# A change to a kernel

A Trainium2 kernel in raw Bass. Each change is traced through the code before it is run; then its result is given, and at the end why.

## The inputs

From the reference program:

~~~python
D_MODEL = 2048
BATCH = 1
SEQ = 256
DEPTH = 1
MIX_WIDTH = D_MODEL // 2
N_BRANCHES = 3
EPS = 1e-6
CHUNK = 128
GM_WIDTH = MIX_WIDTH
GM_GROUP_CH = 128
GM_GROUPS = GM_WIDTH // GM_GROUP_CH
S5_WIDTH = MIX_WIDTH
S5_GROUP_CH = 16
S5_GROUPS = S5_WIDTH // S5_GROUP_CH
S5_STATE = 64
DT_MIN = 1e-3
DT_MAX = 1e-1
SB_WIDTH = MIX_WIDTH
SB_HEAD_DIM = 128
SB_HEADS = SB_WIDTH // SB_HEAD_DIM
SB_BLOCK = 128
PROJ_COLS = 2 * GM_WIDTH + S5_WIDTH + 3 * SB_WIDTH + N_BRANCHES * D_MODEL
D_FF = 4 * D_MODEL
CHUNK_2 = 64
D_A = 768
K_A = 31
POOL_WINDOWS = (2, 4, 8, 16)
N_POOL_GROUPS = 4
POOL_GROUP = 128
D_B = N_POOL_GROUPS * POOL_GROUP
D_C = 768
K_C = 3
D_IN = 2 * D_A + D_B + 3 * D_C
N_BRANCH = 3
D_FF_2 = 4 * D_MODEL
_first_inputs = second_inputs
_narrow_inputs = second_inputs
_drawn_inputs = setup_inputs
def setup_inputs(seed=0):
    out = dict(first_inputs(seed))
    for name, value in second_inputs(seed + 1).items():
        if name != "x":
            out[name + "_2"] = value
    return out
def setup_inputs(seed=0):
    import zlib
    import numpy as np
    out = dict(_drawn_inputs(seed))
    spreads = {}
    factors = {'gm_norm_g': 3.339,
     's5_lambda_re': 64.0,
     's5_lambda_im': 30.184,
     's5_log_dt': 30.168,
     's5_b_re': 42.136,
     's5_b_im': 42.216,
     's5_c_re': 41.984,
     's5_c_im': 41.72,
     's5_b_glu': 29.852}
    for name, (base, spread) in spreads.items():
        noise = np.random.default_rng([zlib.crc32(name.encode()), seed]).standard_normal(out[name].shape)
        drawn = base * np.exp(spread * noise) if base else spread * noise
        out[name] = __import__('jax').numpy.asarray(drawn.astype(out[name].dtype))
    for name, factor in factors.items():
        out[name] = (out[name] * factor).astype(out[name].dtype)
    return out
~~~

## The kernel

This version passes the check below. Parts that the changes do not touch are left out, as marked.

~~~python
from contextlib import ExitStack
import numpy as np
import concourse.bass as bass
from concourse import mybir
F32 = mybir.dt.float32
F32R = mybir.dt.float32r
ALU = mybir.AluOpType
ACT = mybir.ActivationFunctionType
P = 128
D = 2048
L = 256
EPS = 1e-6
# ... lines 13 to 36 left out
def build(nc, a, out):
    ctx = ExitStack()
    def sem(name):
        return ctx.enter_context(nc.semaphore(name))
    def sb(name, shape, dt=F32, to=ctx):
        n = int(np.prod(shape[1:]))
        whole = -(-n // 32) * 32
        t = to.enter_context(nc.sbuf_tensor(name, [P, whole], dt))
        names = "abc"[:len(shape) - 1]
        return t[:, 0:n].rearrange(f"p ({' '.join(names)}) -> p {' '.join(names)}", **dict(zip(names, shape[1:])))
# ... lines 47 to 52 left out
    def block(name, w, nk, c0, n=512):
# ... lines 54 to 100 left out
    for b, (w, nk, c0, n) in enumerate(plan):
# ... lines 102 to 111 left out
    GN = {g: n for n, g in enumerate(GATES)}
    raw = [sem(f"raw{i}_landed") for i in range(NRAW)]
    hi, lo, mm = sem("unit_hi"), sem("unit_lo"), sem("unit_matmul")
    acc = [sem(f"acc{i}_evicted") for i in range(2)]
    full = [sem(f"tb{i}_full") for i in range(4)]
    free = [sem(f"tb{i}_free") for i in range(4)]
    ld = {n: sem("ld_" + n) for n in ("vec", "s5p", "cst", "s5b", "s5bt", "gmg", "gw", "s5c", "dw", "bgl", "x", "fg", "bglu2", "pm",
                                      "wgrp", "fg2")}
    ld_xt = [sem(f"ld_xt{k}") for k in range(8)]
    ld_x0 = [sem(f"ld_x0_{k}") for k in range(8)]
    ld_gb = [sem(f"ld_gate_bias{i}") for i in range(2)]
    stored = sem("stored")
    ld_w0, ld_x_first, first_hi, first_lo, zeroed, warmed = (sem(n) for n in ("ld_first_tile", "ld_first_input", "first_tile_hi", "first_tile_lo", "zeroed", "table_warmed"))
    x_hi, x_lo = sem("x_hi"), sem("x_lo")
    ya_hi = sem("ya_hi")
    put_hi, put_lo = sem("placed_hi"), sem("placed_lo")
    squared, rooted, root_sqrt = sem("squared"), sem("root_vector"), sem("root_sqrt")
    par_v, par_a = sem("s5_par_vector"), sem("s5_par_scalar")
    gx_done, powers, c_done, ws_done = sem("gain_x2"), sem("s5_powers"), sem("s5_c"), sem("gm_tril")
    ca_done, ab_done = sem("s5_ca"), sem("s5_ab")
    scan, ug_done = sem("s5_scan"), sem("s5_gelu")
# ... lines 133 to 138 stand in the diff
    za_sig, ua_prod, pads = sem("glu2_sigmoid"), sem("glu2_product"), sem("pads")
    ca_tap, bn, bn_sqrt, ln_done, lg_sig, va_done = (sem("ca_" + n) for n in ("tap", "stats", "sqrt", "norm", "sigmoid", "silu"))
    zc_prod, cc_tap, vc_done = sem("cc_product"), sem("cc_tap"), sem("cc_out")
    pool_hi = sem("pool_hi")
    x5_done, y_out, y_out_a = sem("final_gain"), sem("final_out"), sem("final_out_scalar")
    last_half, fin_x, fin_root, fin_sqrt = (sem("final_" + n) for n in ("half_multiplied", "residual", "root", "sqrt"))
    X = sb("X", [P, 2, D])
# ... lines 146 to 149 left out
    pre = ExitStack()
    BS = sb("BS", [P, 2, 1024], to=pre)
    ABT = sb("ABT", [P, 2, 8, P], to=pre)
    pre.close()
    YAH, YAL = sb("YAH", [P, 8, L], F32R), sb("YAL", [P, 8, L], F32R)
    CST = sb("CST", [P, 5 * P])
# ... lines 156 to 162 left out
    IDENT, TRI, ONES = CST[:, 0:P], CST[:, P:2 * P], CST[:, 2 * P:3 * P]
    AFTER, BOUND = CST[:, 3 * P:4 * P], CST[:, 4 * P:5 * P]
# ... lines 165 to 173 left out
    TOT, RS = [stat(2) for _ in range(7)], [stat(2) for _ in range(7)]
    R_X0, R_V, R_1, R_2, R_3, R_4, R_5 = range(7)
    SQUARED = (8, 12, 20, 28, 36, 44, 52)
    WIDTH = (D, 1024, D, D, D, D, D)
    R23 = stat(2)
    gain_x2 = stat(16)
    BNS, MV, LRS = [stat(12) for _ in range(2)], [stat(2) for _ in range(2)], [stat(1) for _ in range(2)]
    def rooted_at(r):
        return 3 * r + 3
    one = ExitStack()
    UT = sb("UT", [P, 8, L], to=one)
    GR = sb("GR", [P, 4096], to=one)
    s5 = ExitStack()
    CT = sb("CT", [P, 2, 1024], to=s5)
    CA_ = sb("CAK", [P, 2, 1024], to=s5)
    SS = sb("SS", [P, 2, 32, P], to=s5)
    AP = sb("AP", [P, 3, 32, 8], to=s5)
    A1 = sb("A1", [P, 2, 32], to=s5)
# ... lines 192 to 202 stand in the diff
    UG = [GR[:, 3072:4096].rearrange("p (a n) -> p a n", a=2), X[:, 1, 0:1024].rearrange("p (a n) -> p a n", a=2)]
    SGA = GR[:, :].rearrange("p (a n) -> p a n", a=2)
    pool = SS[:, :, :, :].rearrange("p a j t -> p (a j t)")
    XS = pool[:, 0:4096].rearrange("p (a n) -> p a n", a=2)
# ... lines 207 to 211 left out
    HW = 384
    SCAN = 3 * 29
    ZSb, SPb = QKV[:, 0, 0:4 * HW], QKV[:, 1, 0:4 * HW]
    ABZ = [pool[:, 4096 + 1024 * i:5120 + 1024 * i] for i in range(4)]
    CTV, CAV = ([t[:, i, :].rearrange("p (j c) -> p j c", c=32) for i in range(2)] for t in (CT, CA_))
    m1 = ExitStack()
    YB, HB, XB, HT, YT = {}, {}, {}, {}, {}
# ... lines 219 to 223 left out
    FG = sb("FG", [P, D], F32, m1)
    m1.close()
    two = ExitStack()
    MG = sb("MG", [P, 2, D], to=two)
    ZA = MG[:, :, :].rearrange("p a n -> p (a n)")[:, 0:3072].rearrange("p (a n) -> p a n", a=2)
    ZB = MG[:, :, :].rearrange("p a n -> p (a n)")[:, 3072:4096].rearrange("p (a n) -> p a n", a=2)
    ZCb = sb("ZCb", [P, 2 * 2304], to=two)
    ZC = ZCb[:, :].rearrange("p (a n) -> p a n", a=2)
    SG2 = ZCb[:, 0:2 * D].rearrange("p (a n) -> p a n", a=2)
    UA = sb("UA", [P, 6, 30 + L], to=two)
    CA = sb("CA", [P, 6, L], to=two)
    VT = sb("VT", [P, 2, 768], to=two)
    PC = sb("PC", [P, 6, 2 + L], to=two)
    GBT = sb("GBT", [P, 6, L], to=two)
    PM = sb("PM", [P, 4, 2, L], to=two)
    PT = sb("PT", [P, 4, L], to=two)
    WG = sb("WG", [P, 4, P], to=two)
    WGC = sb("WGC", [P, 6, L], to=two)
    two.close()
    BG = VT[:, :, :].rearrange("p a n -> p (a n)")
    m2 = ExitStack()
    FG2 = sb("FG2", [P, D], F32, m2)
# ... lines 246 to 250 left out
    m2.close()
    TBU, used = {}, [0] * 4
    def banks(task, n, of):
        for i in range(n):
            b = of[i % len(of)]
            used[b] += 1
            TBU[task, i] = (b, used[b])
    banks("ab", 4, (0, 1, 2, 3))
    banks("ut", 4, (0, 1, 2, 3))
    for r in range(4):
        banks(("bu", r), 4, (0, 1, 2, 3))
    banks("k0", 1, (0,))
    banks("gm0", 4, (2, 3))
# ... lines 264 to 271 stand in the diff
        banks(("at_o", hg), 2, (0, 1))
    banks("ua", 3, (0, 1))
    for task, n in (("gbt", 3), ("pc", 3), ("pm", 2), ("wg", 2)):
        banks(task, n, (2, 3))
    banks("ca", 4, (0, 1))
    banks("lg", 3, (0, 1))
    YA0 = {"gm0": 0, "gm1": 2, ("at_o", 0): 4, ("at_o", 1): 6}
# ... lines 279 to 284 left out
    TN = {name: n for n, name in enumerate(TURNS)}
    TBUF = [("1" if n < TN["m2", 0] else "2", n % 2) for n in range(len(TURNS))]
    TURNED_AT = {}
    PUT0 = {"gt": 0, "yb": 4, "yc2": 8, "ya2": 11}
    before, behind = [[] for _ in range(NU + 1)], [[] for _ in range(NU + 1)]
    HN = {(tag, j, b): 16 * n + 2 * j + b for n, tag in enumerate("12") for j in range(8) for b in range(2)}
    def at(task, unit, steps=1, pace=1.0):
        for i in range(steps):
            behind[unit + int(i / pace)].append(task)
# ... lines 294 to 304 left out
    at("ab", 22, 2)
    at("s5_out", 23, 6)
    at("ut", 25)
# ... lines 308 to 310 left out
    at("k0", 36)
# ... lines 312 to 316 left out
    for name in ("v", "u", "glu"):
        for c in range(2):
            at(("ev", name), last(name, c))
    for c in range(6):
        at(("ev", "qkv"), max(last("qkv", c), 128))
    at("gm_tril", 32)
    at("v_norm", 32, 3)
    at("gm0", 41, 4)
# ... lines 325 to 338 stand in the diff
        at_front(("gate", g), last(g, c) + shut)
        at_front(("sigm", g), last(g, c) + shut + 1)
    for br in ("ba", "bc", "bb", "b2b", "b2c", "b2a"):
# ... lines 342 to 391 left out
    def evicted(e, *name):
        b = B[name]
        e.wait_ge(acc[b % 2], b // 2 + 1)
    def multiplied(e, *name):
        e.wait_ge(mm, last(*name) + 1)
    def filled(e, *use):
        b, n = TBU[use]
        e.wait_ge(full[b], n)
        return TB[b]
    def emptied(e, *use):
        b, n = TBU[use]
        e.wait_ge(free[b], n)
    def freed(ins, *use):
        ins.then_inc(free[TBU[use][0]], 1)
# ... lines 406 to 423 left out
    def _(e):
# ... lines 425 to 428 left out
        early.append((CST[:, :], a["cst"], ld["cst"]))
# ... lines 430 to 435 left out
        for u in range(NU):
            if 0 < u < len(early):
                dst, src, landed = early[u]
                e.dma_start(dst, src).then_inc(landed, 16)
            for n, (g, c) in enumerate(GATES):
                if u == first(g, c) + 6:
                    if n >= 2:
                        evicted(e, *GATES[n - 2])
# ... lines 444 to 446 left out
            if u == 132:
                for k in range(4):
                    emptied(e, ("y", k), 0)
                e.dma_start(BGL[:, :], row(a["s5_b_glu"][0], 1024)).then_inc(ld["bgl"], 16)
# ... lines 451 to 453 left out
            if u == first("h1", 0, 0) + 10:
                e.wait_ge(mgv, 8)
                e.dma_start(FG, row(a["final_g"], D)).then_inc(ld["fg"], 16)
# ... lines 457 to 461 left out
                e.dma_start(PM[:, :, :, :], a["pmat"]).then_inc(ld["pm"], 16)
                e.dma_start(WG[:, :, :], a["w_pool_grp_2"][0].rearrange("g c d -> c g d")).then_inc(ld["wgrp"], 16)
            if u == first("h2", 0, 0) + 10:
# ... lines 465 to 470 stand in the diff
                    if tn >= 2:
                        e.wait_ge(turn_lo, 2 * tn - 2)
                    tag, q = TBUF[tn]
# ... lines 474 to 477 left out
            w, nk, c0, n = plan[b]
            if u >= NRAW:
                e.wait_ge(lo, u - NRAW + 1)
            if u == 0:
                e.dma_start(RAW[0][:, 0, :], w[0:P, c0:c0 + n]).then_inc(ld_w0, 16)
                e.dma_start(RAW[0][:, 1, :], w[P:2 * P, c0:c0 + n]).then_inc(raw[0], 16)
                continue
            e.dma_start(RAW[u % NRAW][:, :, 0:n], w[2 * i * P:(2 * i + 2) * P, c0:c0 + n].rearrange("(t p) n -> p t n", p=P)
                        ).then_inc(raw[u % NRAW], 16)
        for half in range(2):
# ... lines 488 to 494 left out
    def _(e):
        def bank(*use):
            b, n = TBU[use]
            if n > 1:
                e.wait_ge(free[b], n - 1)
            return TB[b], full[b]
        def transposes(t, src, n=2):
            for m in range(n):
                for half in range(2):
                    ins = e.transpose(t[:, m * L + half * P:m * L + half * P + P], src(m, half), IDENT)
            return ins
        def operands(b, i):
# ... lines 507 to 514 left out
            if kind in ("glu", "bb", "b2c", "b2a") and name[1] == 0:
                e.wait_ge(put_lo, PUT0[{"glu": "gt", "bb": "yb", "b2c": "yc2", "b2a": "ya2"}[kind]] + i + 1)
# ... lines 517 to 545 left out
        def products(u, x, half):
            b, i = units[u]
            w, nk, c0, n = plan[b]
# ... lines 549 to 576 left out
        def ut():
# ... lines 578 to 580 left out
            for k in range(4):
                t, done = bank("ut", k)
                transposes(t, lambda m, half: XIN[:, half, (2 * k + m) * P:(2 * k + m) * P + P]).then_inc(done, 1)
            yield
        def ab():
            e.wait_ge(ab_done, 2)
            e.wait_ge(ld["cst"], 16)
            for k in range(4):
                t, done = bank("ab", k)
# ... lines 590 to 592 left out
                ins.then_inc(done, 1)
                if k % 2:
                    yield
        def s5_bu(r):
# ... lines 597 to 601 left out
            to = [bank(("bu", r), i) for i in range(4)]
            for qq in range(2):
                q = 2 * r + qq
                for ri in range(2):
                    for k in range(2):
                        for i in range(4):
# ... lines 608 to 610 left out
                            if qq and ri and k:
                                ins.then_inc(to[i][1], 1)
            yield
        def k0():
            e.wait_ge(c_done, 6)
            t, done = bank("k0", 0)
# ... lines 617 to 622 left out
            ins.then_inc(done, 1)
            yield
        def s5_y(n):
# ... lines 626 to 629 left out
            t, done = bank(("y", n), 0)
            for m in range(2):
                q = 2 * n + m
                ue = UT[:, q, :].rearrange("p (c i k) -> p k i c", i=8, k=2)[:, 0]
# ... lines 634 to 648 left out
            ins.then_inc(done, 1)
            yield
        def gm(c):
            for half in range(2):
                if half == 0:
                    e.wait_ge(vn_done, 2)
                    e.wait_ge(ws_done, 1)
                t, done = bank(f"gm{c}", half)
                for g in range(4):
                    ins = e.matmul(t[:, g * P:g * P + P], WS[:, 4 * c + g, :], VG[:, half, (4 * c + g) * P:(4 * c + g) * P + P],
                                   start=True, stop=True)
                ins.then_inc(done, 1)
                yield
            for k in range(2):
                if k == 0:
                    emptied(e, f"gm{c}", 1)
# ... lines 665 to 705 stand in the diff
                for m in range(2):
                    hh = 2 * hp + m
                    vc = D + (4 * hg + hh) * P
                    w = ZSb[:, hh * HW:hh * HW + HW]
                    e.matmul(t[:, m * L:m * L + P], QKV[:, 0, vc:vc + P], w[:, 0:P], start=True, stop=True)
                    e.matmul(t[:, m * L + P:m * L + L], QKV[:, 0, vc:vc + P], w[:, P:L], start=True, stop=False)
                    ins = e.matmul(t[:, m * L + P:m * L + L], QKV[:, 1, vc:vc + P], w[:, L:HW], start=False, stop=True)
                ins.then_inc(done, 1)
            yield
        def plain_turn(task, src, ready):
            for k in range(3):
                if k == 0:
                    ready()
                t, done = bank(task, k)
                transposes(t, lambda m, half: src[:, half, (2 * k + m) * P:(2 * k + m) * P + P]).then_inc(done, 1)
                yield
        def conv_back():
            e.wait_ge(ca_tap, 31 * 6)
            for half in range(2):
                for q, (c0, n) in enumerate(((0, 4), (4, 2))):
                    t, done = bank("ca", 2 * half + q)
                    for m in range(n):
                        ins = e.transpose(t[:, m * P:m * P + P], CA[:, c0 + m, half * P:half * P + P], IDENT)
                    ins.then_inc(done, 1)
                yield
        def pool_means():
            evicted(e, "zb", 0)
            e.wait_ge(ld["pm"], 16)
            for g in range(0, 4, 2):
                t, done = bank("pm", g // 2)
# ... lines 736 to 739 left out
                ins.then_inc(done, 1)
                yield
        def pool_groups():
            emptied(e, "pm", 0)
            emptied(e, "pm", 1)
            e.wait_ge(ld["wgrp"], 16)
            for g in range(0, 4, 2):
                t, done = bank("wg", g // 2)
                for m in range(2):
# ... lines 749 to 755 stand in the diff
                 "gbt": lambda: plain_turn("gbt", ZC, lambda: evicted(e, "zc", 1)),
                 "pc": lambda: plain_turn("pc", ZC[:, :, 768:1536], lambda: e.wait_ge(zc_prod, 1)),
                 "pm": pool_means, "wg": pool_groups}
        for n in range(4):
            tasks["bu", n] = lambda n=n: s5_bu(n)
            tasks["y", n] = lambda n=n: s5_y(n)
# ... lines 762 to 768 stand in the diff
        e.dma_start(XST[:, 0, :], a["x_t"][0:P, :]).then_inc(ld_x_first, 16)
        e.dma_start(VEC[:, :], a["vecs"]).then_inc(ld["vec"], 16)
        e.dma_start(XST[:, 1, :], a["x_t"][P:2 * P, :]).then_inc(ld_xt[0], 16)
        e.wait_ge(zeroed, 1)
        e.activation(UT[:, 1, 0:1], UT[:, 0, 0:1], ACT.Copy).then_inc(warmed, 1)
        def cut(u):
# ... lines 775 to 779 left out
            e.activation(WH[u % NSPL][:, :, 0:n], RAW[u % NRAW][:, :, 0:n], ACT.Copy).then_inc(hi, 1)
        def stream(u, front):
            if u == 0:
                front()
                e.wait_ge(ld_w0, 16)
                e.activation(WH[0][:, 0, :], RAW[0][:, 0, :], ACT.Copy).then_inc(first_hi, 1)
                front()
                e.wait_ge(raw[0], 16)
                e.activation(WH[0][:, 1, :], RAW[0][:, 1, :], ACT.Copy).then_inc(hi, 1)
# ... lines 789 to 796 left out
        def squares(src, r, c):
            for half in range(2):
# ... lines 799 to 801 left out
                e.activation(JK[:, :], src[:, half, 512 * c:512 * c + 512], ACT.Square, accum_out=SUMS[r][:, half, c:c + 1]
# ... lines 803 to 806 left out
        def pair(t, n=2):
            return t[:, 0:n * L].rearrange("p (m t) -> p m t", m=n)
        def x_split():
            e.wait_ge(ld["vec"], 16)
            for k in range(16):
# ... lines 812 to 815 left out
                e.activation(XTH[:, k, :], XST[:, k, :], ACT.Copy, scale=VEC[:, V_N1 + k:V_N1 + k + 1]).then_inc(x_hi, 1)
# ... lines 817 to 864 left out
        def ab():
# ... lines 866 to 871 left out
        def ut():
# ... lines 873 to 882 left out
        def s5_bu(r):
            for i in range(4):
                t = filled(e, ("bu", r), i)
                dst = SS[:, :, :, :].rearrange("p a (q i) n -> p q i a n", i=4)[:, 2 * r:2 * r + 2, i]
                freed(e.activation(dst, t[:, :].rearrange("p (q a n) -> p q a n", q=2, a=2), ACT.Copy), ("bu", r), i)
            yield
        def k0():
            e.wait_ge(squared, SQUARED[R_V])
            t = filled(e, "k0", 0)
            freed(e.activation(K0, t[:, 0:256].rearrange("p (q c) -> p q c", q=8), ACT.Copy), "k0", 0)
            yield
        def gm_turn(c):
            yield
            yield
            for k in range(2):
                t = filled(e, f"gm{c}", 2 + k)
                kk = 4 * c + 2 * k
                e.activation(YAH[:, kk:kk + 2, :], pair(t), ACT.Copy).then_inc(ya_hi, 1)
                yield
        def place(task, src, n):
            for k in range(0, n, 2):
                e.activation(YAH[:, k:k + 2, :], src[:, k:k + 2, :], ACT.Copy).then_inc(put_hi, 1)
                yield
        def s5_gelu():
            for n in range(4):
                emptied(e, ("y", n), 0)
            e.activation(UT[:, :, :], UT[:, :, :], ACT.Gelu_apprx_tanh).then_inc(ug_done, 1)
            yield
        def gt():
            e.wait_ge(ug_done, 1)
            multiplied(e, "ba", 3)
            yield from place("gt", UT, 8)
        def glu_out():
            for c in range(2):
                sg = SG[:, :, 512 * c:512 * c + 512]
# ... lines 918 to 929 stand in the diff
            for hh in range(4):
                t = filled(e, ("at_z", hg), hh)
                freed(e.activation(ZSb[:, hh * HW:hh * HW + HW], t[:, 0:HW], ACT.Copy, scale=128.0 ** -0.5), ("at_z", hg), hh)
            yield
        def at_soft(hg):
            emptied(e, ("at_z", hg), 3)
            e.activation(SPb, ZSb, ACT.Abs).then_inc(at_s, 1)
            yield
            e.wait_ge(at_s, 3 * hg + 1)
# ... lines 939 to 944 stand in the diff
            e.activation(ZSb, ZSb, ACT.Exp).then_inc(at_e, 1)
            yield
        def at_out(hg):
            if hg == 0:
                multiplied(e, "glu", 1)
            for hp in range(2):
                t = filled(e, ("at_o", hg), hp)
                k = 4 * hg + 2 * hp
# ... lines 953 to 959 stand in the diff
            cs = [c for h, c in GATES if h == g]
            for c in cs:
                evicted(e, g, c)
# ... lines 963 to 965 left out
        def split():
            for tn, (task, *at_) in enumerate(TURNS):
                tag, q = TBUF[tn]
                src = YT[tag][q].rearrange("p t (k i) -> p t k i", k=4)
# ... lines 970 to 983 left out
                if task in GAIN:
                    for k in range(4):
                        kk = 4 * at_[0] + k
                        ins = e.activation(TURN_TO[task][0][:, kk, :].rearrange("p (t i) -> p t i", t=8), src[:, :, k, :], ACT.Copy,
# ... lines 988 to 990 left out
                else:
                    e.activation(by_tokens(turn_to(task, at_)[0]), src, ACT.Copy).then_inc(turn_hi, 2)
# ... lines 993 to 1064 left out
        def zc_out():
            e.wait_ge(xf_done, 8)
            for c in range(5):
# ... lines 1068 to 1071 left out
                for half in range(2):
                    ins = e.activation(ZC[:, half, 512 * c:512 * c + n], ACC[:, 2 * (b % 2) + half, 0:n], ACT.Copy,
# ... lines 1074 to 1076 left out
        def zb_out():
            b = B["zb", 0]
            multiplied(e, "zb", 0)
            for half in range(2):
                ins = e.activation(ZB[:, half, :], ACC[:, 2 * (b % 2) + half, :], ACT.Copy, scale=R23[:, half:half + 1])
            ins.then_inc(acc[b % 2], 1)
            yield
        def pool_means():
            for n in range(2):
                t = filled(e, "pm", n)
                freed(e.activation(PT[:, 2 * n:2 * n + 2, :], pair(t), ACT.Copy), "pm", n)
                yield
        def pool_groups():
            multiplied(e, "o1", 6, 3)
            for n in range(2):
                t = filled(e, "wg", n)
                for m in range(2):
                    g = 2 * n + m
                    e.activation(YAH[:, g, :], t[:, m * L:m * L + L], ACT.Copy, scale=VEC[:, V_PS + g:V_PS + g + 1]
                                 ).then_inc(pool_hi, 1)
                yield
        def place_c():
            e.wait_ge(vc_done, 1)
            multiplied(e, "b2b", 3)
            yield from place("yc2", GBT, 6)
        def place_a():
            e.wait_ge(va_done, 3)
            multiplied(e, "b2c", 3)
            yield from place("ya2", CA, 6)
        tasks = {"x_split": x_split, "x_norm": x_norm, "s5_par": s5_par, "ab": ab, "ut": ut, "k0": k0, "v_norm": v_norm, "s5_gelu": s5_gelu, "gt": gt,
# ... lines 1107 to 1113 stand in the diff
                 ("root", "x1"): lambda: root_after(R_1), ("root", "x2"): lambda: root_after(R_2),
                 ("root", "x3"): lambda: root_after(R_4),
                 ("ev", "h1"): lambda: hidden_out("1", R_1), ("ev", "h2"): lambda: hidden_out("2", R_4),
                 ("sq", "y"): y_squares,
# ... lines 1118 to 1121 left out
        def qkv_out():
            for n in range(4):
                emptied(e, ("y", n), 0)
            yield from scaled_out("qkv", 6, lambda half, c: QKV[:, half, 512 * c:512 * c + 512], ACT.Copy, R_X0)
# ... lines 1126 to 1132 stand in the diff
        run(e, stream, tasks)
        for half in range(2):
            e.wait_ge(fin_x, half + 1)
            e.wait_ge(squared, SQUARED[R_5] - 2 + half)
# ... lines 1137 to 1142 left out
            e.activation(X[:, half, 1536:2048], HB["2"][0][:, half, :], ACT.Copy, scale=RS[R_5][:, half:half + 1]).then_inc(y_out_a, 1)
    @blk.vector
    def _(e):
        e.memset(UT[:, 0, :], 0.0).then_inc(zeroed, 1)
        def cut(u):
# ... lines 1148 to 1151 left out
            e.tensor_tensor(l, r, h, ALU.subtract).then_inc(lo, 1)
        def stream(u, front):
            if u == 0:
                front()
                e.wait_ge(first_hi, 1)
                e.tensor_tensor(WL[0][:, 0, :], RAW[0][:, 0, :], WH[0][:, 0, :], ALU.subtract).then_inc(first_lo, 1)
                front()
                e.wait_ge(hi, 1)
                e.tensor_tensor(WL[0][:, 1, :], RAW[0][:, 1, :], WH[0][:, 1, :], ALU.subtract).then_inc(lo, 1)
# ... lines 1161 to 1175 left out
        def pair(t, n=2):
            return t[:, 0:n * L].rearrange("p (m t) -> p m t", m=n)
        def x_split():
            for k in range(16):
                e.wait_ge(x_hi, k + 1)
                e.scalar_tensor_tensor(out=XTL[:, k, :], in0=XST[:, k, :], scalar=VEC[:, V_N1 + k:V_N1 + k + 1], in1=XTH[:, k, :],
                                       op0=ALU.mult, op1=ALU.subtract).then_inc(x_lo, 1)
# ... lines 1183 to 1251 left out
        def s5_mat():
# ... lines 1253 to 1260 left out
            e.tensor_tensor(AP[:, 0, :, 0], u0[:, 0:32], u1[:, 0:32], ALU.subtract).then_inc(powers, 1)
# ... lines 1262 to 1266 left out
            for s, n in enumerate((1, 2, 4)):
# ... lines 1268 to 1275 left out
                e.tensor_tensor(AP[:, 0, :, n:2 * n], v0, v1, ALU.subtract).then_inc(powers, 1)
# ... lines 1277 to 1295 left out
            e.tensor_tensor(z[0], z[0], z[1], ALU.subtract).then_inc(ab_done, 1)
# ... lines 1297 to 1301 left out
        def s5_out():
# ... lines 1303 to 1315 left out
            e.tensor_tensor(CTV[0], CTV[0], t1, ALU.subtract).then_inc(c_done, 1)
# ... lines 1317 to 1321 left out
            e.scalar_tensor_tensor(out=CTV[1], in0=CTV[1], scalar=-1.0, in1=t0, op0=ALU.mult, op1=ALU.subtract).then_inc(c_done, 1)
# ... lines 1323 to 1336 left out
            e.tensor_tensor(CAV[1], CAV[1], t0, ALU.subtract).then_inc(ca_done, 1)
            yield
        def s5_scan():
            Sv = SS[:, :, :, :].rearrange("p a j (i c) -> p a j i c", c=16)
            n = [0]
            def step(dst, src, power, w, pause):
# ... lines 1343 to 1351 left out
                e.tensor_tensor(t1, src[:, ::-1], ii, ALU.mult).then_inc(scan, 1)
# ... lines 1353 to 1355 left out
                e.tensor_tensor(dst, dst, t0, ALU.add).then_inc(scan, 1)
# ... lines 1357 to 1359 left out
                e.tensor_tensor(dst, dst, t1, ALU.add).then_inc(scan, 1)
# ... lines 1361 to 1372 left out
        def s5_y(n):
# ... lines 1374 to 1380 left out
            freed(ins, ("y", n), 0)
# ... lines 1382 to 1392 left out
        def gm(c):
            evicted(e, "u", c)
            for half in range(2):
                t = filled(e, f"gm{c}", half)
                for g in range(4):
                    ug = UG[c][:, half, g * P:g * P + P]
                    ins = e.scalar_tensor_tensor(out=ug, in0=t[:, g * P:g * P + P], scalar=VEC[:, V_GB + 4 * c + g:V_GB + 4 * c + g + 1],
                                                 in1=ug, op0=ALU.add, op1=ALU.mult)
                freed(ins, f"gm{c}", half)
                yield
            for k in range(2):
                kk = 4 * c + 2 * k
                low_part(YAL[:, kk:kk + 2, :], YAH[:, kk:kk + 2, :], ya_hi, YA0[f"gm{c}"] + k + 1, f"gm{c}", 2 + k)
                yield
        def low_part(dst, h, copied, n, *use):
            t = TB[TBU[use][0]]
            e.wait_ge(copied, n)
            freed(e.tensor_tensor(dst, pair(t), h, ALU.subtract), *use)
        def place(task, src, n):
            for k in range(0, n, 2):
                e.wait_ge(put_hi, PUT0[task] + k // 2 + 1)
                e.tensor_tensor(YAL[:, k:k + 2, :], src[:, k:k + 2, :], YAH[:, k:k + 2, :], ALU.subtract).then_inc(put_lo, 1)
# ... lines 1415 to 1420 stand in the diff
                for half in range(2):
                    ins = e.tensor_tensor(SG[:, half, 512 * c:512 * c + 512], ACC[:, 2 * (b % 2) + half, :],
# ... lines 1423 to 1434 stand in the diff
            yield
            e.wait_ge(at_s, 3 * hg + 3)
            e.scalar_tensor_tensor(out=SPb, in0=ZSb, scalar=0.0, in1=SPb, op0=ALU.max, op1=ALU.add).then_inc(at_m, 1)
            yield
            e.wait_ge(at_m, hg + 1)
# ... lines 1440 to 1445 stand in the diff
            for hh in range(4):
                t = filled(e, ("at_c", hg), hh)
                zs = ZSb[:, hh * HW:hh * HW + HW]
                freed(e.tensor_tensor(zs, zs, t[:, 0:HW], ALU.subtract), ("at_c", hg), hh)
            yield
        def at_out(hg):
            for hp in range(2):
                k = 4 * hg + 2 * hp
                low_part(YAL[:, k:k + 2, :], YAH[:, k:k + 2, :], ya_hi, YA0["at_o", hg] + hp + 1, ("at_o", hg), hp)
            yield
        def gate_out(g, SGx, rs):
            for c in [c for h, c in GATES if h == g]:
                n, b = GN[g, c], B[g, c]
                if g == "ga" and c == 0:
# ... lines 1460 to 1466 stand in the diff
                if g == "g2a":
                    e.wait_ge(mgv, 8 + c + 1)
                e.wait_ge(ld_gb[n % 2], 16 * (n // 2 + 1))
# ... lines 1470 to 1475 left out
        def branch_first(br, g, SGx, M):
            for c in range(4):
                b, cs = B[br, c], slice(512 * c, 512 * c + 512)
                if br == "ba" and c == 0:
                    for i in range(4):
                        filled(e, ("bu", 3), i)
                if br == "b2b" and c == 0:
                    filled(e, "ua", 2)
                    filled(e, "pm", 1)
# ... lines 1485 to 1488 left out
        def branch_next(br, g, SGx, M, merged):
            for c in range(4):
# ... lines 1491 to 1495 left out
                evicted(e, br, c)
# ... lines 1497 to 1500 left out
        def turn():
            for tn, (task, *at_) in enumerate(TURNS):
                tag, q = TBUF[tn]
                if task[0] == "h":
                    j, b = at_
                    e.wait_ge(hid, HN[task[1], j, b] + 1)
                    src = HB[task[1]][b]
                else:
                    c = at_[0]
                    src = (MG if task == "m2" else X)[:, :, 512 * c:512 * c + 512]
# ... lines 1511 to 1521 left out
        def split():
            for tn, (task, *at_) in enumerate(TURNS):
                tag, q = TBUF[tn]
                src = YT[tag][q].rearrange("p t (k i) -> p t k i", k=4)
# ... lines 1526 to 1534 left out
                else:
                    yh, yl = turn_to(task, at_)
                    e.wait_ge(turn_hi, 2 * tn + 2)
                    e.tensor_tensor(by_tokens(yl), src, by_tokens(yh), ALU.subtract).then_inc(turn_lo, 2)
# ... lines 1539 to 1649 left out
        def gain_back():
            for k in range(3):
                t = filled(e, "lg", k)
# ... lines 1653 to 1656 left out
                freed(ins, "lg", k)
# ... lines 1658 to 1661 left out
        def taps_c():
            e.wait_ge(pads, 2)
            for k in range(3):
                emptied(e, "pc", k)
# ... lines 1666 to 1676 left out
        def pool_groups():
            for n in range(2):
                e.wait_ge(pool_hi, 2 * n + 2)
                t = TB[TBU["wg", n][0]]
                for m in range(2):
                    g = 2 * n + m
                    ins = e.scalar_tensor_tensor(out=YAL[:, g, :], in0=t[:, m * L:m * L + L], scalar=VEC[:, V_PS + g:V_PS + g + 1],
                                                 in1=YAH[:, g, :], op0=ALU.mult, op1=ALU.subtract)
                freed(ins, "wg", n)
# ... lines 1686 to 1692 stand in the diff
                 ("branch", "b2b"): lambda: branch_first("b2b", "g2b", SG2, MG),
                 ("branch", "b2c"): lambda: branch_next("b2c", "g2c", SG2, MG, 8),
                 ("branch", "b2a"): lambda: branch_next("b2a", "g2a", SG2, MG, 12),
# ... lines 1696 to 1698 left out
                 ("ev", "o1"): lambda: o_out("1"), ("ev", "o2"): lambda: o_out("2"), ("gain", "y"): y_gain,
                 "block1_end": block1_end, ("ev", "za"): za_out, ("ev", "zc"): zc_out, "cc": conv_c_out, "taps": taps, "ln": norm, "lg": gain_back, "taps_c": taps_c,
                 "wg": pool_groups, "place_c": lambda: place("yc2", GBT, 6), "place_a": lambda: place("ya2", CA, 6)}
# ... lines 1702 to 1708 stand in the diff
            tasks["gate", g] = lambda g=g, SGx=SGx, rs=rs: gate_out(g, SGx, rs)
        run(e, stream, tasks)
        for half in range(2):
# ... lines 1712 to 1719 left out
            e.tensor_scalar(t5, t5, 1.0 / D, EPS, ALU.mult, ALU.add).then_inc(fin_root, 1)
# ... lines 1721 to 1728 left out
    def _(e):
# ... lines 1730 to 1742 left out
        tasks = {"gm_tril": gm_tril, "block1_end": pad}
# ... lines 1744 to 1790 left out
~~~

## The check

Each version is built for the chip and then run in the instruction-level simulator with its race detector on. The run must end, and the outputs must be finite and agree with the reference within bounds. A version can fail by a data race, a semaphore race, a deadlock, NaN or inf, wrong values, a read of memory that it has not written, or a refusal by the build. The simulator fills memory that was never written with NaN and refuses most reads of bytes that still belong to an earlier tile. The race detector takes semaphore waits and drains, with what follows from them, as order. Queue order serves between TensorE's matmuls and transposes, except in the row-tile case below; on another engine it does not order a compute instruction's write after an earlier compute instruction's read, whatever the distance. It also counts as data races, when nothing orders them, two engines on one PSUM bank and 32-partition quadrant, reads included; two matmuls from different row tiles of one tiling mode into one bank and quadrant; and two Pool instructions in which different Q7 cores both read or both write the same 16 partitions, the cores being counted from each operand's start partition. A wait on an engine's compute instruction covers its earlier compute instructions. Most reads of SBUF or PSUM bytes last written under another tensor's name are refused, padding included.

## Change 1, to the kernel above

~~~diff
--- before.py
+++ after.py
@@ -133,6 +133,9 @@
     vn_done, sig, mgv = sem("gm_v_norm"), sem("gate_sigmoid"), sem("merged")
     glu_sig = sem("glu_sigmoid")
     at_s, at_m, at_k, at_e = sem("at_soft"), sem("at_softplus"), sem("at_mask"), sem("at_exp")
+    tri_done, at_hi, at_lo = sem("at_triangle"), sem("at_after_hi"), sem("at_after_lo")
+    qk_turned, qk_moved = sem("qk_turned"), [sem(f"qk_moved{b}") for b in range(2)]
+    gate_turned, gate_moved, gate_done = sem("glu_turned"), sem("glu_moved"), sem("glu_product")
     hid, xf_done, r23_done = sem("hidden_squared"), sem("block1_final"), sem("block2_rms")
     turned, turn_hi, turn_lo = sem("turned"), sem("turned_hi"), sem("turned_lo")
     moved = [sem(f"turned_moved{i}") for i in range(2)]
@@ -192,11 +195,20 @@
     TMP = sb("TMP", [P, 2, 2, 512], to=s5)
     s5.close()
     QKV = sb("QKV", [P, 2, 3072], to=one)
-    QT = sb("QT", [P, 8, L], to=one)
-    KT = sb("KT", [P, 8, L], to=one)
-    SG = sb("SG", [P, 2, D], to=one)
+    qk = ExitStack()
+    QKT = [sb(f"{n}T{b}", [P, 8, P], to=qk) for n in "QK" for b in range(2)]
+    SG = sb("SG", [P, 2, D], to=qk)
+    qk.close()
+    SPR = [[sb(f"SP{n}{hg}", [P, 2048], F32R, one) for n in "HL"] for hg in (1, 0)][::-1]
     BGL = sb("BGL", [P, 1024], to=one)
+    TRIR = sb("TRIR", [P, 2 * P], F32R, one)
     one.close()
+    QKF = SG[:, :, :].rearrange("p a n -> p (a n)")
+    QK = [(1024 * k + 512 * b, QKF[:, 1024 * n:1024 * n + 1024].rearrange("p (g h n) -> p g h n", g=4, h=2), QKT[2 * k + b], b)
+          for n, (k, b) in enumerate(((0, 0), (0, 1), (1, 0), (1, 1)))]
+    GT = [(SG[:, k, 1024:2048].rearrange("p (g h n) -> p g h n", g=4, h=2), y)
+          for k, y in enumerate((BGL[:, :].rearrange("p (h t n) -> p h t n", h=2, t=4),
+                                 QKV[:, :, 1536:2048].rearrange("p h (t n) -> p h t n", t=4)))]
     VG = GR[:, 0:2048].rearrange("p (a n) -> p a n", a=2)
     WS = GR[:, 2048:3072].rearrange("p (g s) -> p g s", g=8)
     GMG = GR[:, 3072:4096]
@@ -264,8 +276,6 @@
     banks("gm1", 4, (2, 3))
     for n in range(4):
         banks(("y", n), 1, (n,))
-    banks("glu", 4, (0, 1, 2, 3))
-    banks("at_t", 8, (0, 1, 2, 3))
     for hg in range(2):
         banks(("at_z", hg), 4, (0, 1, 2, 3))
         banks(("at_c", hg), 4, (0, 1, 2, 3))
@@ -325,14 +335,22 @@
     at("gm1", 49, 4)
     at("s5_gelu", 128)
     at("gt", 129, 4)
-    at("glu_gate", 177, 4)
-    at("at_t", 181, 8)
-    for hg in range(2):
-        at(("at_z", hg), 189 + 9 * hg)
-        at(("at_s", hg), 190 + 9 * hg, 4)
-        at(("at_c", hg), 195 + 9 * hg)
-        at(("at_e", hg), 196 + 9 * hg)
-        at(("at_o", hg), 197 + 9 * hg)
+    at("tri", 130)
+    QK_AT = (130, 137, 145, 153)
+    for u in QK_AT:
+        at("qk_turn", u)
+    for hg, z, w, out_ in ((0, 151, 169, 177), (1, 179, 192, 194)):
+        at(("at_z", hg), z)
+        at(("at_s", hg), z + 1, 4)
+        at(("at_h", hg), z + 6)
+        at(("at_c", hg), z + 8)
+        at(("at_e", hg), z + 10)
+        at(("at_w", hg), w)
+        at(("at_o", hg), out_)
+    GT_AT = (176, 177)
+    for u in GT_AT:
+        at("glu_turn", u)
+    at("glu_gate", 183, 2)
     at("yb", 224, 4)
     for g, c in GATES:
         shut = 1 if c == 3 else 2
@@ -465,6 +483,17 @@
                 e.wait_ge(turned, TN["m2", 3] + 1)
                 e.wait_ge(mgv, 16)
                 e.dma_start(FG2[:, :], row(a["g_final_2"], D)).then_inc(ld["fg2"], 16)
+            for n, (_, t_, y, b) in enumerate(QK):
+                if u == QK_AT[n] + 7:
+                    e.wait_ge(qk_turned, n + 1)
+                    for t in range(4):
+                        e.dma_start(y[:, :, :].rearrange("p (h t) n -> p h t n", h=2)[:, :, t, :],
+                                    t_[32 * t:32 * t + 32, :, :, :]).then_inc(qk_moved[b], 16)
+            for n, (t_, y) in enumerate(GT):
+                if u == GT_AT[n] + 7:
+                    e.wait_ge(gate_turned, n + 1)
+                    for t in range(4):
+                        e.dma_start(y[:, :, t, :], t_[32 * t:32 * t + 32, :, :, :]).then_inc(gate_moved, 16)
             for tn, name in enumerate(TURNS):
                 if u == TURNED_AT[name] + 7:
                     e.wait_ge(turned, tn + 1)
@@ -665,41 +694,31 @@
                 t, done = bank(f"gm{c}", 2 + k)
                 transposes(t, lambda m, half: UG[c][:, half, (2 * k + m) * P:(2 * k + m) * P + P]).then_inc(done, 1)
                 yield
-        def glu_gate():
-            for k in range(4):
-                if k == 0:
-                    e.wait_ge(glu_sig, 2)
-                t, done = bank("glu", k)
-                transposes(t, lambda m, half: SG[:, half, (2 * k + m) * P:(2 * k + m) * P + P]).then_inc(done, 1)
-                yield
-        def at_turn():
-            for n in range(8):
-                src, h = 1024 * (n // 4), 2 * (n % 4)
-                if n == 0:
-                    evicted(e, "qkv", 4)
-                    evicted(e, "qkv", 5)
-                t, done = bank("at_t", n)
-                transposes(t, lambda m, half: QKV[:, half, src + (h + m) * P:src + (h + m) * P + P]).then_inc(done, 1)
-                yield
+        def head(k, h):
+            return QKT[2 * k + h // 4][:, :, :].rearrange("p t (h i) -> p t h i", h=4)[:, :, h % 4, :]
         def at_scores(hg):
-            emptied(e, "at_t", 7)
+            e.wait_ge(qk_moved[hg], 128)
             for hh in range(4):
-                h = 4 * hg + hh
+                q, k = head(0, 4 * hg + hh), head(1, 4 * hg + hh)
                 t, done = bank(("at_z", hg), hh)
-                e.matmul(t[:, 0:L], KT[:, h, 0:P], QT[:, h, :], start=True, stop=True)
-                e.matmul(t[:, L:HW], KT[:, h, P:L], QT[:, h, P:L], start=True, stop=True).then_inc(done, 1)
+                e.matmul(t[:, 0:L], k[:, 0:4, :], q, start=True, stop=True)
+                e.matmul(t[:, L:HW], k[:, 4:8, :], q[:, 4:8, :], start=True, stop=True).then_inc(done, 1)
             yield
         def at_after(hg):
-            e.wait_ge(at_k, 2 * hg + 2)
+            e.wait_ge(tri_done, 1)
+            e.wait_ge(at_lo, hg + 1)
             for hh in range(4):
-                sp = SPb[:, hh * HW:hh * HW + HW]
+                sh, sl = (x[:, hh * HW:hh * HW + HW] for x in SPR[hg])
                 t, done = bank(("at_c", hg), hh)
-                e.matmul(t[:, 0:P], TRI, sp[:, 0:P], start=True, stop=True)
-                e.matmul(t[:, P:L], TRI, sp[:, P:L], start=True, stop=False)
-                e.matmul(t[:, P:L], ONES, sp[:, L:HW], start=False, stop=True)
-                e.matmul(t[:, L:HW], TRI, sp[:, L:HW], start=True, stop=True).then_inc(done, 1)
+                e.matmul(t[:, 0:HW], TRIR[:, 0:P], sh, start=True, stop=False)
+                e.matmul(t[:, P:L], TRIR[:, P:2 * P], sh[:, L:HW], start=False, stop=False)
+                e.matmul(t[:, P:L], TRIR[:, P:2 * P], sl[:, L:HW], start=False, stop=False)
+                e.matmul(t[:, 0:HW], TRIR[:, 0:P], sl, start=False, stop=True).then_inc(done, 1)
             yield
         def at_out(hg):
+            if hg == 0:
+                evicted(e, "qkv", 4)
+                evicted(e, "qkv", 5)
             e.wait_ge(at_e, hg + 1)
             for hp in range(2):
                 t, done = bank(("at_o", hg), hp)
@@ -749,7 +768,7 @@
                     ins = e.matmul(t[:, m * L:m * L + L], WG[:, g + m, :], PT[:, g + m, :], start=True, stop=True)
                 ins.then_inc(done, 1)
                 yield
-        tasks = {"ab": ab, "ut": ut, "k0": k0, "gm0": lambda: gm(0), "gm1": lambda: gm(1), "glu_gate": glu_gate, "at_t": at_turn,
+        tasks = {"ab": ab, "ut": ut, "k0": k0, "gm0": lambda: gm(0), "gm1": lambda: gm(1),
                  "ua": lambda: plain_turn("ua", ZA, lambda: e.wait_ge(ua_prod, 1)),
                  "ca": conv_back,
                  "lg": lambda: plain_turn("lg", VT, lambda: e.wait_ge(ln_done, 2)),
@@ -762,7 +781,7 @@
         for hg in range(2):
             tasks["at_z", hg] = lambda hg=hg: at_scores(hg)
             tasks["at_c", hg] = lambda hg=hg: at_after(hg)
-            tasks["at_o", hg] = lambda hg=hg: at_out(hg)
+            tasks["at_w", hg] = lambda hg=hg: at_out(hg)
         run(e, stream, tasks)
     @blk.scalar
     def _(e):
@@ -918,12 +937,11 @@
                 evicted(e, "glu", c)
                 e.activation(sg, sg, ACT.Sigmoid).then_inc(glu_sig, 1)
                 yield
-        def at_turn():
-            for n in range(8):
-                dst, h = (QT, KT)[n // 4], 2 * (n % 4)
-                t = filled(e, "at_t", n)
-                freed(e.activation(dst[:, h:h + 2, :], pair(t), ACT.Copy), "at_t", n)
-                yield
+        def tri():
+            for n in range(4):
+                emptied(e, ("y", n), 0)
+            e.activation(TRIR[:, :], CST[:, P:3 * P], ACT.Copy).then_inc(tri_done, 1)
+            yield
         def at_scores(hg):
             if hg == 1:
                 filled(e, ("at_o", 0), 1)
@@ -939,6 +957,13 @@
             e.activation(SPb, SPb, ACT.Exp, scale=-1.0).then_inc(at_s, 1)
             e.wait_ge(at_s, 3 * hg + 2)
             e.activation(SPb, SPb, ACT.Ln, bias=1.0).then_inc(at_s, 1)
+            yield
+        def at_high(hg):
+            if hg == 0:
+                for b in range(2):
+                    e.wait_ge(qk_moved[b], 128)
+            e.wait_ge(at_k, 2 * hg + 1)
+            e.activation(SPR[hg][0][:, 0:4 * HW], SPb, ACT.Copy).then_inc(at_hi, 1)
             yield
         def at_exp(hg):
             emptied(e, ("at_c", hg), 3)
@@ -953,7 +978,7 @@
                 e.activation(YAH[:, k:k + 2, :], pair(t), ACT.Copy).then_inc(ya_hi, 1)
             yield
         def yb():
-            emptied(e, "glu", 3)
+            e.wait_ge(gate_done, 2)
             multiplied(e, "bc", 3)
             yield from place("yb", UT, 8)
         def sigmoid(g, SGx):
@@ -1107,7 +1132,7 @@
                  ("ev", "s5in"): lambda: scaled_out("s5in", 2, lambda half, c: XIN[:, half, 512 * c:512 * c + 512], ACT.Copy, R_X0),
                  ("ev", "v"): v_out, ("ev", "u"): u_out,
                  ("ev", "qkv"): lambda: qkv_out(), ("ev", "glu"): glu_out,
-                 "gm0": lambda: gm_turn(0), "gm1": lambda: gm_turn(1), "at_t": at_turn, "yb": yb,
+                 "gm0": lambda: gm_turn(0), "gm1": lambda: gm_turn(1), "tri": tri, "yb": yb,
                  "split": split,
                  ("sq", "wo1"): lambda: res_squares("wo1", R_1), ("sq", "wo2"): lambda: res_squares("wo2", R_4),
                  ("sq", "x2"): x2_squares,
@@ -1126,7 +1151,7 @@
         for n in range(4):
             tasks["bu", n] = lambda n=n: s5_bu(n)
         for hg in range(2):
-            for name, make in (("at_z", at_scores), ("at_s", at_soft), ("at_e", at_exp), ("at_o", at_out)):
+            for name, make in (("at_z", at_scores), ("at_s", at_soft), ("at_h", at_high), ("at_e", at_exp), ("at_o", at_out)):
                 tasks[name, hg] = lambda hg=hg, make=make: make(hg)
         for g, SGx in (("ga", SGA), ("gb", SGA), ("gc", SG), ("g2b", SG2), ("g2c", SG2), ("g2a", SG2)):
             tasks["sigm", g] = lambda g=g, SGx=SGx: sigmoid(g, SGx)
@@ -1415,6 +1440,7 @@
                 yield
         def glu_out():
             e.wait_ge(ld["bgl"], 16)
+            filled(e, ("at_c", 0), 3)
             for c in range(2):
                 b = B["glu", c]
                 multiplied(e, "glu", c)
@@ -1423,12 +1449,30 @@
                                           BGL[:, 512 * c:512 * c + 512], ALU.add)
                 ins.then_inc(acc[b % 2], 1)
                 yield
+        def qk_turn():
+            for n, (c0, t_, y, b) in enumerate(QK):
+                evicted(e, "qkv", n)
+                for half in range(2):
+                    ins = e.transpose(t_[:, :, half, :].rearrange("p g (k i) -> p k g i", k=4),
+                                      QKV[:, half, c0:c0 + 512].rearrange("p (k g j) -> p k g j", k=4, g=4))
+                ins.then_inc(qk_turned, 1)
+                yield
+        def glu_turn():
+            for n, (t_, y) in enumerate(GT):
+                e.wait_ge(glu_sig, n + 1)
+                for half in range(2):
+                    ins = e.transpose(t_[:, :, half, :].rearrange("p g (k i) -> p k g i", k=4),
+                                      SG[:, half, 512 * n:512 * n + 512].rearrange("p (k j g) -> p k g j", k=4, g=4))
+                ins.then_inc(gate_turned, 1)
+                yield
         def glu_gate():
-            for k in range(4):
-                t = filled(e, "glu", k)
-                if k == 0:
-                    e.wait_ge(put_lo, PUT0["gt"] + 4)
-                freed(e.tensor_tensor(UT[:, 2 * k:2 * k + 2, :], UT[:, 2 * k:2 * k + 2, :], pair(t), ALU.mult), "glu", k)
+            e.wait_ge(put_lo, PUT0["gt"] + 4)
+            e.wait_ge(gate_moved, 128)
+            for n, (t_, y) in enumerate(GT):
+                for h in range(2):
+                    u = UT[:, 4 * n:4 * n + 4, h * P:h * P + P].rearrange("p k (t i) -> p t k i", t=4)
+                    ins = e.tensor_tensor(u, u, y[:, h, :, :].rearrange("p t (k i) -> p t k i", k=4), ALU.mult)
+                ins.then_inc(gate_done, 1)
                 yield
         def at_soft(hg):
             yield
@@ -1440,6 +1484,11 @@
             for buf, keep, op in ((SPb, AFTER, ALU.mult), (ZSb, BOUND, ALU.min)):
                 v = buf.rearrange("p (h b c) -> p h b c", h=4, b=3)[:, :, 0:3:2, :]
                 e.tensor_tensor(v, v, keep.unsqueeze(1).unsqueeze(1).to_broadcast([P, 4, 2, P]), op).then_inc(at_k, 1)
+            yield
+        def at_low(hg):
+            e.wait_ge(at_hi, hg + 1)
+            h, l = (x[:, 0:4 * HW] for x in SPR[hg])
+            e.tensor_tensor(l, SPb, h, ALU.subtract).then_inc(at_lo, 1)
             yield
         def at_weights(hg):
             e.wait_ge(at_k, 2 * hg + 2)
@@ -1460,7 +1509,7 @@
                     filled(e, "gm1", 2)
                     filled(e, "gm1", 3)
                 if g == "gc" and c == 0:
-                    filled(e, "glu", 3)
+                    e.wait_ge(gate_moved, 128)
                 if g == "g2b" and c == 0:
                     filled(e, "pc", 2)
                     filled(e, "gbt", 2)
@@ -1686,7 +1735,7 @@
                 yield
         tasks = {"x_split": x_split, "x_norm": x_norm, "s5_par": s5_par, "s5_mat": s5_mat, "s5_out": s5_out, "scan": s5_scan, "v_norm": v_norm,
                  "gm0": lambda: gm(0), "gm1": lambda: gm(1), "gt": lambda: place("gt", UT, 8), ("ev", "glu"): glu_out,
-                 "glu_gate": glu_gate, "yb": lambda: place("yb", UT, 8),
+                 "qk_turn": qk_turn, "glu_turn": glu_turn, "glu_gate": glu_gate, "yb": lambda: place("yb", UT, 8),
                  ("branch", "ba"): lambda: branch_first("ba", "ga", SGA, X),
                  ("branch", "bc"): lambda: branch_next("bc", "gc", SG, X, 0),
                  ("branch", "bb"): lambda: branch_next("bb", "gb", SGA, X, 4),
@@ -1702,7 +1751,7 @@
         for n in range(4):
             tasks["y", n] = lambda n=n: s5_y(n)
         for hg in range(2):
-            for name, make in (("at_s", at_soft), ("at_c", at_weights), ("at_o", at_out)):
+            for name, make in (("at_s", at_soft), ("at_h", at_low), ("at_c", at_weights), ("at_o", at_out)):
                 tasks[name, hg] = lambda hg=hg, make=make: make(hg)
         for g, SGx, rs in (("ga", SGA, RS[R_X0]), ("gb", SGA, RS[R_X0]), ("gc", SG, RS[R_X0]), ("g2b", SG2, R23), ("g2c", SG2, R23),
                            ("g2a", SG2, R23)):
~~~

### Trace

**Step 1, hunks in order.**
- New semaphores: tri_done, at_hi, at_lo, qk_turned, qk_moved[2], gate_turned, gate_moved, gate_done.
- QT/KT become QKT (four [P,8,P]) with SG on stack `qk`, which is closed. SPR (four F32R [P,2048]) takes the freed bytes; TRIR is new; QK and GT are staging views.
- PSUM uses "glu" and "at_t" go.
- New units for tri, qk_turn, at_h, at_w, glu_turn and the attention tasks.
- Sync: 16 DMAs for Q/K, 8 for the gate.
- TensorE: at_scores reads QKT, at_after reads TRIR/SPR, at_out also waits for V.
- ScalarE: tri, at_high, a new wait in yb.
- VectorE: glu_out waits on at_c, then qk_turn, glu_turn, glu_gate, at_low; gc waits on gate_moved.

**Step 2, layout.** Inside `one`, after UT (8 KiB) and GR (16 KiB): QKV 24..48 KiB, QKT 48..64, SG 64..80. SPR is allocated for hg 1 first, so SPH1/SPL1 lie on QKT and SPH0/SPL0 on SG, 32 KiB against 32 KiB. BGL keeps 80..84 and TRIR takes 84..85. The s5 buffers end at 83.25, so TRIR overlays none of them. Growth is 1 KiB in a region that `two` already fills to 86,912 bytes, against 87,040; the total cannot be formed from the printed lines.

**Step 3, is the Q/K permutation consistent?** `"p (k g j) -> p k g j"` takes head k, dim 32g+j. A 32×32 transpose puts it at partition 32t+j, place (g, half, 32k+i), token 128·half+32t+i. The DMA reads `t_[32 * t:32 * t + 32]` as (j, g, h, n), 32·4·2·128 elements, into [128, 2, 128], so partition 4j+g. Q and K get the same dim permutation and scores sum over it. `head` reads 32-token chunk h·4+t, which gives tokens in order. k[:, 0:4] is 128 stationary columns, q is 256 moving columns.

**Step 4, is the gate put at the right channel?** Here `"p (k j g) -> p k g j"`: channel 128k+4j+g. Partition 4j+g after the DMA is that channel inside tile k. y is (h, t, 32k+i). UT's view `"p k (t i) -> p t k i"` and y's `"p t (k i) -> p t k i"` agree axis by axis.

**Step 5, semaphore counts.** QK n = 0, 2 carry b = 0 and n = 1, 3 carry b = 1: 2·4·16 = 128 each. The gate: 2·4·16 = 128. Every wait is for the total, so no partial completion of another DMA can meet it, which is the hazard the Trainium skill's DMA page warns of.

**Step 6, unit numbers.** Blocks with 16 k-tiles take 8 units, those with 8 take 4. The plan is not printed; the schedule fits qkv last at 127, 135, 143, 151, 159, 167 and glu at 171, 175 (yb at 224 fits gc and bc after glu). Does any task wait for a later one? qk_turn at 130, 137, 145, 153 follows each eviction. TensorE at_z 0 at 151 needs sync's u = 152, whose wait is on VectorE's task at 145. at_h 0 at 157 needs u = 160, which waits on VectorE at 153 and on RAW slots of units NRAW earlier. at_w 0 at 169 follows qkv 5. VectorE glu_out at 171 waits for at_c 0, issued at 159. glu_gate at 183 needs sync's u = 184, whose wait is on VectorE at 177. No cycle appears.

**Step 7, can at_z 0 overwrite Q/K before they are turned?** ZSb and SPb cover QKV columns 0:1536, the sources of n = 0, 1, 2. ScalarE waits for TensorE, which waited `qk_moved[hg], 128`; the n = 2 DMAs followed `qk_turned` ≥ 3. The n = 3 source, 1536:2048, is outside. The gate DMA later writes there, after gate_turned 2, which covers that earlier transpose.

**Step 8, SG reuse.** qk_turn's first write to SG covers old SS bytes, its later ones old AP, A1 and TMP bytes. It follows eviction of qkv 0, and `qkv_out` first waits for all four y uses to be emptied, covering TensorE reads and VectorE's own scan. at_high 0 then overwrites SG bytes after both qk_moved totals. glu_out returns to SG after `filled(e, ("at_c", 0), 3)`, the last SPR[0] read; at_low is covered through at_lo. Every SG byte read afterwards is rewritten under SG: columns 0:1024 by glu_out, 1024:2048 by glu_turn.

**Step 9, SPR[1] on QKT.** at_high 1 waits `at_k` ≥ 3, after VectorE's mask, after ScalarE's softplus, after all the at_z 1 matmuls. Both heads' reads are finished. at_low 1 waits at_hi 2.

**Step 10, BGL as DMA target.** The first gate DMA waits only gate_turned 1, yet glu_out c = 1 reads BGL[512:1024]. Does that read come earlier? It runs at 175, glu_turn 0 at 176 on the same queue, so gate_turned 1 covers it under step 6's numbering. This depends on that unprinted plan.

**Step 11, at_after.** First matmul covers 0:384 with start=True; ONES times block 2 is added to P:L for hi and lo; the last adds TRI·lo over 0:384. This equals the old sum, one group per bank. TRIR is TRI then ONES from CST[P:3P]; ScalarE's read of CST follows ld cst through TensorE's ab and the y chain. SPR holds rounded hi and remainder as F32R, 1536 columns written and 1536 read.

**Step 12, SPb order and banks.** at_high waits 2hg+1, the SPb mask, issued before ZSb's. at_low's read follows at_hi. Next SPb overwrite follows at_o 0, at_e and at_weights. TensorE's order z, c, w, z, c, w matches `banks`. Removed uses drop their waits consistently: yb has gate_done, gc has gate_moved, which covers glu_turn's reads of SG.

**Step 13, sync's names.** The new loops rebind n and b before `plan[b]`; the line setting b is among those left out just above, so it is not judged.

**Step 14, forecast.** No fault is established. The riskiest access is SPH0 written over the staged Q/K in SG, closed by `e.wait_ge(qk_moved[b], 128)` for both b. Residual doubt is the plan's numbering for BGL and the unseen space total. A pass is expected.

Verdict before the run: it passes the check (chance of passing: 80 in 100).

### Result

The version was refused by the build.

~~~text
AssertionError: matmul: the stationary operand (lhsT) lowers to [[1024, 128], [128, 4], [1, 32]], which must be a [K, M] pattern with exactly one free dimension (got 3 dims including the partition dim); slice or rearrange lhsT so its free dims merge (the compiler back end: "RHS AP can only have one free dimension")
  line 523, in build: @blk.tensor
  line 785, in _: run(e, stream, tasks)
  line 439, in run: next(live[t], None)
  line 704, in at_scores: e.matmul(t[:, 0:L], k[:, 0:4, :], q, start=True, stop=True)
~~~

## Trying a fix

The message refuses the stationary operand of the first matmul in `at_scores`: `k[:, 0:4, :]` lowers to `[[1024, 128], [128, 4], [1, 32]]`. The 1024 is the row of a `QKT` tile and 128 its partitions. `k[:, 0:4, :]` takes four 32-token pieces that lie 128 elements apart, because each 128-wide row of `QKT` holds 32 tokens of four heads. Step 128 over runs of 32 cannot merge into one free dimension. The second matmul's `k[:, 4:8, :]` has the same slip. The new `head` and the Q/K layout set it off. A repair can make each head's 128 keys contiguous. Putting (head, half) in the rows and the token inside the row does this in the existing DMAs; `SG` staging is ordered to match, so they keep their number of dimensions.

~~~diff
--- before.py
+++ after.py
@@ -205,5 +205,5 @@
     one.close()
     QKF = SG[:, :, :].rearrange("p a n -> p (a n)")
-    QK = [(1024 * k + 512 * b, QKF[:, 1024 * n:1024 * n + 1024].rearrange("p (g h n) -> p g h n", g=4, h=2), QKT[2 * k + b], b)
+    QK = [(1024 * k + 512 * b, QKF[:, 1024 * n:1024 * n + 1024].rearrange("p (g h n) -> p g h n", g=4, h=8), QKT[2 * k + b], b)
           for n, (k, b) in enumerate(((0, 0), (0, 1), (1, 0), (1, 1)))]
     GT = [(SG[:, k, 1024:2048].rearrange("p (g h n) -> p g h n", g=4, h=2), y)
@@ -488,5 +488,5 @@
                     e.wait_ge(qk_turned, n + 1)
                     for t in range(4):
-                        e.dma_start(y[:, :, :].rearrange("p (h t) n -> p h t n", h=2)[:, :, t, :],
+                        e.dma_start(y[:, :, 32 * t:32 * t + 32],
                                     t_[32 * t:32 * t + 32, :, :, :]).then_inc(qk_moved[b], 16)
             for n, (t_, y) in enumerate(GT):
@@ -696,5 +696,6 @@
                 yield
         def head(k, h):
-            return QKT[2 * k + h // 4][:, :, :].rearrange("p t (h i) -> p t h i", h=4)[:, :, h % 4, :]
+            r = 2 * (h % 4)
+            return QKT[2 * k + h // 4][:, r:r + 2, :].rearrange("p a n -> p (a n)")
         def at_scores(hg):
             e.wait_ge(qk_moved[hg], 128)
@@ -702,6 +703,6 @@
                 q, k = head(0, 4 * hg + hh), head(1, 4 * hg + hh)
                 t, done = bank(("at_z", hg), hh)
-                e.matmul(t[:, 0:L], k[:, 0:4, :], q, start=True, stop=True)
-                e.matmul(t[:, L:HW], k[:, 4:8, :], q[:, 4:8, :], start=True, stop=True).then_inc(done, 1)
+                e.matmul(t[:, 0:L], k[:, 0:P], q, start=True, stop=True)
+                e.matmul(t[:, L:HW], k[:, P:L], q[:, P:L], start=True, stop=True).then_inc(done, 1)
             yield
         def at_after(hg):
@@ -1454,5 +1455,5 @@
                 evicted(e, "qkv", n)
                 for half in range(2):
-                    ins = e.transpose(t_[:, :, half, :].rearrange("p g (k i) -> p k g i", k=4),
+                    ins = e.transpose(t_[:, :, half:8:2, :].rearrange("p g k i -> p k g i"),
                                       QKV[:, half, c0:c0 + 512].rearrange("p (k g j) -> p k g j", k=4, g=4))
                 ins.then_inc(qk_turned, 1)
~~~

Each head is now 256 adjacent columns, so the key operand is 128 columns at step 1 and the query operand merges too. The DMA writes `[128, 8, 32]` from `[32, 4, 8, 32]`, as many dimensions as before, and the semaphore totals stay at 128. The new risk is an index slip among head, half and token block. VectorE's and ScalarE's code was not reached by the build, so its transposes or a race may still fail. Chance of passing: 70 in 100.

The patched version passed the check.

The run confirms that the 128 adjacent key columns are accepted and that the reordered `SG` staging, DMAs and queries pass with them; the patched version was not run on a chip. The patch cures the fault for the check and adds no wait. It gives up run length: each Q/K DMA now writes eight 32-element runs per partition in place of two of 128. No hunk was tested alone.

## Why change 1 failed

The rule is the compiler back end's, as the build's assertion quotes it: outside `perf_mode=DoubleRow`, a stationary operand has one free dimension once its dimensions are merged; here the two free dimensions, of 4 and 32 elements, would merge only if the outer step equaled the inner count times the inner step. Before the change, `KT[:, h, 0:P]` and `KT[:, h, P:L]` kept to it, because `KT` stored each head's tokens in one row of L.

On a chip. The build refuses this version, so no program exists and nothing reaches a chip.

The trace in hindsight. Step 3 went wrong. It ended with "k[:, 0:4] is 128 stationary columns, q is 256 moving columns": it counted elements and token order, and took any pattern of 128 elements to serve as lhsT. The strides were never written out, although the declaration of `QKT` and the rearrange in `head` give them. The removed `KT[:, h, 0:P]` beside the added `k[:, 0:4, :]` showed the change of form in the diff.

The dimension and token order that step 3 recounted were right, and the patched version keeps both. The other stationary operands added, `TRIR[:, 0:P]` and `TRIR[:, P:2 * P]`, have one free dimension, so step 11's operands are legal on this point. Steps 2 and 5 recount correctly on the s5 tiles' end and the `qk_moved` totals. Step 14 named the SPH0 overwrite of SG as the riskiest access, while the fault lay in the operand form. Its doubts about the plan's numbering and the space total did not turn into faults in the patched version's run.

To carry over. When a layout change gives a matmul without `perf_mode=DoubleRow` a rearranged stationary operand, write out its step and count per dimension and see that the free dimensions merge into one; a correct column count is not enough.
